# A change to a kernel

A Trainium2 kernel in Tile. Each change is traced through the code before it is run; then its result is given, and at the end why.

## The inputs

From the reference program:

~~~python
D_MODEL = 2048
BATCH = 1
SEQ = 512
DEPTH = 1
HEAD_DIM = 128
N_HEADS_A = D_MODEL // 256
N_KV_A = max(1, N_HEADS_A // 4)
N_HEADS_B = D_MODEL // 256
GRID_W = 64
NA_ROWS = 8
NA_COLS = 16
Q_BLOCK = 128
ROPE_THETA = 10000.0
ROPE_AXIS_DIM = HEAD_DIM // 2
D_FF = -(-(8 * D_MODEL) // (3 * 256)) * 256
NORM_EPS = 1e-6
IN_SPLITS = (
    N_HEADS_A * HEAD_DIM,
    N_KV_A * HEAD_DIM,
    N_KV_A * HEAD_DIM,
    N_HEADS_B * HEAD_DIM,
    N_HEADS_B * HEAD_DIM,
    N_HEADS_B * HEAD_DIM,
    D_MODEL,
    D_MODEL,
)
D_IN = sum(IN_SPLITS)
kernel_name = "hybrid_gqa_natten_gated_encoder_block"
_drawn_inputs = setup_inputs
def setup_inputs(seed: int = 0) -> dict:
    key = jax.random.key(seed)
    ks = jax.random.split(key, 20)
    f32 = jnp.float32
    D = D_MODEL
    def w(k, shape, fan_in):
        return jax.random.normal(k, shape, f32) * (fan_in ** -0.5)
    def gain(k, shape):
        return 1.0 + 0.05 * jax.random.normal(k, shape, f32)
    return {
        "x": jax.random.normal(ks[0], (BATCH, SEQ, D), f32),
        "c": jax.random.normal(ks[1], (BATCH, D), f32),
        "w_ada": w(ks[2], (DEPTH, D, 6 * D), D) * 0.5,
        "b_ada": 0.02 * jax.random.normal(ks[3], (DEPTH, 6 * D), f32),
        "norm1_w": gain(ks[4], (DEPTH, D)),
        "w_in": w(ks[5], (DEPTH, D, D_IN), D),
        "q_norm_w": gain(ks[6], (DEPTH, HEAD_DIM)),
        "k_norm_w": gain(ks[7], (DEPTH, HEAD_DIM)),
        "nat_rpb": 0.1 * jax.random.normal(ks[8], (DEPTH, N_HEADS_B, 2 * NA_ROWS - 1, 2 * NA_COLS - 1), f32),
        "w_oa": w(ks[9], (DEPTH, N_HEADS_A * HEAD_DIM, D), N_HEADS_A * HEAD_DIM),
        "w_ob": w(ks[10], (DEPTH, N_HEADS_B * HEAD_DIM, D), N_HEADS_B * HEAD_DIM),
        "w_out": w(ks[11], (DEPTH, D, D), D),
        "norm2_w": gain(ks[12], (DEPTH, D)),
        "w_ffn_gate": w(ks[13], (DEPTH, D, D_FF), D),
        "w_ffn_up": w(ks[14], (DEPTH, D, D_FF), D),
        "w_ffn_down": w(ks[15], (DEPTH, D_FF, D), D_FF),
        "final_w": gain(ks[16], (D,)),
    }
def setup_inputs(seed=0):
    import zlib
    import numpy as np
    out = dict(_drawn_inputs(seed))
    spreads = {}
    factors = {'b_ada': 3.074,
     'norm1_w': 8.0,
     'q_norm_w': 8.0,
     'k_norm_w': 8.0,
     'nat_rpb': 8.0,
     'norm2_w': 3.782}
    for name, (base, spread) in spreads.items():
        noise = np.random.default_rng([zlib.crc32(name.encode()), seed]).standard_normal(out[name].shape)
        drawn = base * np.exp(spread * noise) if base else spread * noise
        out[name] = __import__('jax').numpy.asarray(drawn.astype(out[name].dtype))
    for name, factor in factors.items():
        out[name] = (out[name] * factor).astype(out[name].dtype)
    return out
~~~

## The kernel

This version passes the check below. Parts that the changes do not touch are left out, as marked.

~~~python
import functools
import itertools
from contextlib import ExitStack
import numpy as np
import concourse.bass as bass
import concourse.tile as tile
from concourse import mybir
from concourse._compat import with_exitstack
from concourse.masks import make_identity
F32 = mybir.dt.float32
F32R = mybir.dt.float32r
AF = mybir.ActivationFunctionType
ALU = mybir.AluOpType
AX = mybir.AxisListType
P = 128
D = 2048
T = 512
NT = T // P
KT = D // P
HD = 128
GRID_W = 64
ROWS = T // GRID_W
WIN = 16
HALF = WIN // 2
DFF = 5632
FT = DFF // P
# ... lines 27 to 29 left out
QA, KA, VA, QB, KB, VB, GA, GB = 0, 1024, 1280, 1536, 2560, 3584, 4608, 6656
RPB_R, RPB_C = 2 * ROWS - 1, 2 * WIN - 1
TB_PAD = 240
TB_LEN = 945
TB_RUN = 720
# ... lines 35 to 43 left out
    col = (t % GRID_W).astype(np.float32)
# ... lines 45 to 65 left out
def encoder_block(ctx: ExitStack, tc, xp, c, vrows, w_mod, w_gmod, b_ada, w_in, q_norm_w, k_norm_w, tb,
                  w_oa, w_ob, w_out, w_gate, w_up, w_down, final_w, rope, wmask, out):
    nc = tc.nc
    V, S, G = nc.vector, nc.scalar, nc.gpsimd
    const = ctx.enter_context(tc.tile_pool(name="const", bufs=1))
    small = ctx.enter_context(tc.tile_pool(name="small", bufs=4))
# ... lines 72 to 74 left out
    wp = tc.alloc_tile_pool(name="wp", bufs=3, side="right")
    io = tc.alloc_tile_pool(name="io", bufs=3, side="right")
    wbufs = {"raw": 4, "w": 3, "pad": 0, "at": 0}
    def wtile(tag):
        at = wbufs["at"]
        return wp.tile([P, 1024 + wbufs["pad"]], F32R, tag=tag, name=tag, bufs=wbufs["w"])[:, at:at + 1024]
    dram = ctx.enter_context(tc.tile_pool(name="dram", bufs=1, space=bass.MemoryType.DRAM))
    def bank(tag):
        return ps.tile([P, 512], F32, tag=tag, name=tag, bufs={"mm": 4, "S": 2, "T": 1, "Y": 1}[tag])
# ... lines 84 to 90 left out
    def split(hi, lo, src, eng=V):
        ins = S.activation(hi, src, AF.Copy)
        if wbufs.get("pin"):
            tc.keep_in_program_order(ins)
        eng.tensor_sub(lo, src, hi)
    def pair(pool, tag, width, bufs):
        return (pool.tile([P, width], F32R, tag=tag + "h", name=tag + "h", bufs=bufs),
                pool.tile([P, width], F32R, tag=tag + "l", name=tag + "l", bufs=bufs))
    def mm3(o, lh, ll, rh, rl, start, stop, **kw):
        nc.tensor.matmul(o, lh, rh, start=start, stop=False, **kw)
        nc.tensor.matmul(o, lh, rl, start=False, stop=False, **kw)
        nc.tensor.matmul(o, ll, rh, start=False, stop=stop, **kw)
    def unit(w, k0, nk, c0, ncol, buf=()):
        pool, tag, bufs = buf or (wp, "raw", wbufs["raw"])
        raw = pool.tile([P, 1024], F32, tag=tag, name=tag, bufs=bufs)
# ... lines 106 to 108 left out
    def wsplit(w, k0, nk, c0, ncol, eng=V):
        raw, _ = unit(w, k0, nk, c0, ncol)
        hi, lo = wtile("whi"), wtile("wlo")
        split(hi[:, :nk * ncol], lo[:, :nk * ncol], raw, eng)
        v = lambda t: t[:, :nk * ncol].rearrange("p (k n) -> p k n", k=nk)
        return v(hi), v(lo)
    def raw_tile(name):
        return wp.tile([P, 1024], F32, tag="raw", name=name, bufs=wbufs["raw"])
    bg = []
    later = []
    between = []
# ... lines 120 to 122 left out
    def pump():
# ... lines 124 to 131 left out
    def form1(ws, c0, g, xs, banks, evac, eng=V):
        nk = 8 // g
        n = len(xs)
        for k0 in range(0, n, nk):
            m = min(nk, n - k0)
            for w, bs in zip(ws, banks):
                hi, lo = wsplit(w, k0, m, c0, g * P, eng)
                for kk in range(m):
                    xh, xl = xs[k0 + kk]
                    for j in range(g):
                        sl = slice(j * P, (j + 1) * P)
# ... lines 143 to 148 left out
    def form2(w, c0, xs, evac, r0=0, eng=V, tiles=range(NT), tags=("mm",) * NT):
        n = len(xs)
        banks = {i: bank(t) for i, t in zip(tiles, tags)}
        for k0 in range(0, n, 2):
            m = min(2, n - k0)
            hi, lo = wsplit(w, r0 + k0, m, c0, 512, eng)
            for kk in range(m):
                xh, xl = xs[k0 + kk]
                for i in tiles:
                    sl = slice(i * P, (i + 1) * P)
                    mm3(banks[i], xh[:, sl], xl[:, sl], hi[:, kk], lo[:, kk], k0 + kk == 0, k0 + kk == n - 1)
            step()
            pump()
        for i in tiles:
            evac(i, banks[i])
# ... lines 164 to 177 left out
    def square(src, acc):
        junk = io.tile([P, 512], F32, tag="io", name="junk")
        return S.activation(junk, src, AF.Square, accum_out=acc)
    def row_rstd(acc):
        ssq = small.tile([P, 1], F32, tag="ssq", name="ssq")
        V.reduce_sum(ssq, acc, axis=AX.X)
# ... lines 184 to 189 left out
    pin = tc.keep_in_program_order
# ... lines 191 to 200 left out
    vrow = io.tile([P, 512], F32, tag="io", name="vrow")[:112, :P]
# ... lines 202 to 224 left out
        V.tensor_scalar(b_s, b_s, 1.0, None, op0=ALU.add)
    abuf = []
    def gate_sums(g, q, acc):
        G.memset(acc, 0.0)
        col = (2 + 3 * g) * D + q * 512
        nc.sync.dma_start(acc[0:1, :], b_ada[:, col:col + 512])
        for k0 in range(0, KT, 2):
            _, r3 = unit(w_gmod, k0, 2, g * D + q * 512, 512, abuf)
            for e in range(2):
                tc.keep_in_program_order(V.scalar_tensor_tensor(
                    acc, r3[:, e], cact[:, k0 + e:k0 + e + 1], acc, op0=ALU.mult, op1=ALU.add))
            yield
    def gate_row(dst, q, acc, tag):
        hi, lo = (io.tile([P, 512], F32R, tag="io", name="ada_s") for _ in range(2))
        split(hi, lo, acc)
        y = bank(tag)
        nc.tensor.matmul(y, ones_r, hi, start=True, stop=False)
        nc.tensor.matmul(y, ones_r, lo, start=False, stop=True)
        o = io.tile([P, 512], F32, tag="io", name="ada_o")
        S.activation(o[0:1, :], y[0:1, :], AF.Copy)
        nc.sync.dma_start(dst[q], o[0:1, :])
    def gate1(q):
        acc = io.tile([P, 512], F32, tag="acc", name="acc", bufs=2)
# ... lines 248 to 252 left out
    def ada_mod(m, k, cb, to, pool, tag, bufs, mine=lambda ins: ins):
        s, b_s, nw, t, b_t = to
        y = small.tile([P, 2, 2], F32, tag="mod", name="mod")
        for j in range(2):
            r0 = (2 * m + 1 - j) * D + k * P
            for e in range(2):
                es = slice(e * 1024, (e + 1) * 1024)
                raw = pool.tile([P, 1024], F32, tag=tag, name="araw", bufs=bufs)
# ... lines 261 to 296 left out
        for _ in range(n):
# ... lines 298 to 315 left out
    def h_tile(k):
# ... lines 317 to 321 left out
        at = dict(scale=s1[:, k:k + 1], bias=t1[:, k:k + 1])
        S.activation(h[:, :T], tp, AF.Identity, **at)
        hf = io.tile([P, T], F32, tag="io", name="hf")
# ... lines 325 to 327 left out
    def kv_w(k, n):
        hi, lo = wsplit(w_in, k, n, KA, 512)
        wkv.update({k + e: (hi[:, e], lo[:, e]) for e in range(n)})
    def kv_mm(k):
        for i in range(NT):
            sl = slice(i * P, (i + 1) * P)
# ... lines 334 to 338 left out
    def block(c0, b, i, ws, ks, a0, k):
        sl = slice(i * P, (i + 1) * P)
# ... lines 341 to 346 left out
    def group_w(c0, a0, k):
        ws = {}
        for k0 in range(a0, k + 1, 2):
            m = min(2, k + 1 - k0)
            hi, lo = wsplit(w_in, k0, m, c0, 512)
# ... lines 352 to 356 left out
    kqw = [wtile(t) for t in ("whi", "wlo")]
# ... lines 358 to 360 left out
    A, B = (QA, GA), (GA + 512, GA + 1024, GA + 1536)
# ... lines 362 to 374 left out
    for m, (ks, work, sums, tiles) in enumerate(stages):
        ahead = []
        if m == 1:
            c0, a0, k = B[0], 0, 1
            ws = group_w(c0, a0, k)
# ... lines 380 to 387 left out
        for groups, a0, k in work:
            for c0 in groups:
                if m == 0:
                    ws = {0: wq} if c0 == QA else group_w(c0, a0, k)
                elif not (ahead and n == 0):
                    ws = group_w(c0, a0, k)
                for i in range(4):
# ... lines 395 to 400 left out
                    acc = accs[c0][i]
# ... lines 402 to 420 left out
    def gates(dst, base, j0, j1, eng=V):
# ... lines 422 to 431 left out
            junk = io.tile([P, 512], F32, tag="io", name="junk")[:, :HD]
            S.activation(junk, src[:, h * HD:(h + 1) * HD], AF.Square, accum_out=acc[:, h:h + 1])
    def norm_rope(src, nh, i, r, w, dst):
# ... lines 435 to 438 left out
        for h in range(nh):
            hs = slice(h * HD, (h + 1) * HD)
# ... lines 441 to 448 left out
        hi, lo = (d.rearrange("p (h t) -> p h t", h=nh)[:, :, i * P:(i + 1) * P] for d in dst)
# ... lines 450 to 453 left out
        for i, src in enumerate(srcs):
# ... lines 455 to 468 left out
    for i in range(NT):
        v = st(F32R)
        vA.append((v[:, :256], v[:, 256:]))
        split(*vA[i], kv[i][:, 256:])
    y_d = [dram.tile([P, T], F32, name=f"y{h}") for h in range(16)]
    def keep_y(h, yb):
        o = io.tile([P, T], F32, tag="y", name="yo", bufs=2)
        S.activation(o, yb, AF.Copy)
        nc.scalar.dma_start(y_d[h], o)
    def softmax(pool, src, scale, w, bufs=2):
        mx = small.tile([P, 1], F32, tag="mx", name="mx")
        V.reduce_max(mx, src, axis=AX.X)
# ... lines 481 to 483 left out
        S.activation(e, src, AF.Exp, bias=mx, scale=scale, accum_out=sm)
        rs = small.tile([P, 1], F32, tag="rs", name="rs")
        V.reciprocal(rs, sm)
        if w == T:
            S.activation(e, e, AF.Copy, scale=rs)
        else:
            V.tensor_scalar(e, e, rs, None, op0=ALU.mult)
        return e
    def att_a(h, q, j, kv):
        kh, kl = (t[:, kv * T:(kv + 1) * T] for t in kT)
        vs = slice(kv * HD, (kv + 1) * HD)
        pts = []
        for i in range(NT):
            if i % 2 == 0:
                pts.append(pair(p_a, "pt", 2 * T, 3))
            sl = slice(j * T + i * P, j * T + (i + 1) * P)
            sc = bank("S")
            mm3(sc, q[0][:, sl], q[1][:, sl], kh, kl, True, True)
            e = softmax(p_a, sc, SCALE, T)
            tp = bank("T")
            for k in range(NT):
                nc.tensor.transpose(tp[:, k * P:(k + 1) * P], e[:, k * P:(k + 1) * P], ident)
            hi, lo = (t.rearrange("p (k q) -> p k q", k=NT)[:, :, i % 2 * P:(i % 2 + 1) * P] for t in pts[-1])
            split(hi, lo, tp.rearrange("p (k q) -> p k q", k=NT))
        yb = bank("Y")
        for n, pt in enumerate(pts):
            ys = yb[:, n * 256:(n + 1) * 256]
            for k in range(NT):
                ks = slice(k * 256, (k + 1) * 256)
                mm3(ys, vA[k][0][:, vs], vA[k][1][:, vs], pt[0][:, ks], pt[1][:, ks], k == 0, k == NT - 1)
# ... lines 514 to 516 left out
    q = pair(p_a, "q", 4 * T, 1)
    for i, r in enumerate(rstds(q1, 4)):
        between.extend((None, functools.partial(norm_rope, q1[i], 4, i, r, nw["q"], q)))
# ... lines 520 to 524 left out
    g1_d = [dram.tile([1, 512], F32, name=f"g1d{q}") for q in range(4)]
    g2_d = [dram.tile([1, 512], F32, name=f"g2d{q}") for q in range(4)]
    p_ar = tc.alloc_tile_pool(name="p_ar", bufs=1, side="right")
    abuf[:] = [p_ar, "araw", 2]
    bg.extend(ada_mod(1, k, cb, (s2, b_sc2, n2, t2, b_sh2), *abuf) for k in range(KT))
    bg.extend(gate1(q) for q in range(4))
    gates(sg_b, GB, 4, 12)
    p_b = tc.alloc_tile_pool(name="p_b", bufs=1, side="right")
    msk = p_b.tile([P, 7 * P], F32, name="msk")
    nc.sync.dma_start(msk, wmask)
    KR = [(0, 2), (0, 3), (1, 4), (2, 4)]
    MS = [3 * P, 0, 0, 5 * P]
    def bias_of(h):
        raw = p_b.tile([P, 768], F32, tag="braw", name="braw", bufs=1)[:, :TB_RUN]
        for cc in range(WIN):
            o = (WIN - 1 - cc) * RPB_R
            nc.sync.dma_start(raw[cc * ROWS:(cc + 1) * ROWS, :], tb[h * ROWS:(h + 1) * ROWS, o:o + TB_RUN])
        bm = p_b.tile([P, 7 * P], F32, tag="bm", name="bm", bufs=2)
        r3 = raw.rearrange("p (c r) -> p c r", r=RPB_R)
        for o, b0, nb in ((0, 0, 3), (3, 1, 2), (5, 0, 2)):
            sl = slice(o * P, (o + nb) * P)
            G.tensor_add(bm[:, sl].rearrange("p (c r) -> p c r", r=ROWS),
                         r3[:, b0 * WIN:(b0 + nb) * WIN, :ROWS],
                         msk[:, sl].rearrange("p (c r) -> p c r", r=ROWS))
        return bm
    def att_b(h, q, k, v, vs):
        bm = bias_of(h)
        pt = [t.rearrange("p (k q) -> p k q", k=NT) for t in pair(p_b, "pt", NT * T, 1)]
        for i in range(NT):
            sl = slice(i * P, (i + 1) * P)
            k0, k1 = KR[i]
            w = (k1 - k0) * P
            sc = bank("S")
            ks = slice(k0 * P, k1 * P)
            mm3(sc[:, :w], q[0][:, sl], q[1][:, sl], k[0][:, ks], k[1][:, ks], True, True)
            s = p_b.tile([P, 384], F32, tag="sb", name="sb", bufs=2)[:, :w]
            V.scalar_tensor_tensor(s, sc[:, :w], SCALE, bm[:, MS[i]:MS[i] + w], op0=ALU.mult, op1=ALU.add)
            e = softmax(p_b, s, 1.0, w, 3)
            tp = bank("T")
            for j in range(k1 - k0):
                nc.tensor.transpose(tp[:, j * P:(j + 1) * P], e[:, j * P:(j + 1) * P], ident)
            split(pt[0][:, k0:k1, sl], pt[1][:, k0:k1, sl], tp[:, :w].rearrange("p (k q) -> p k q", q=P))
        yb = bank("Y")
        qr = {0: (0, 2), 1: (0, 3), 2: (1, 4), 3: (2, 4)}
        for n, kk in enumerate((1, 2, 0, 3)):
            a, b = qr[kk]
            qs = slice(a * P, b * P)
            mm3(yb[:, qs], v[kk][0][:, vs], v[kk][1][:, vs], pt[0][:, kk, qs], pt[1][:, kk, qs],
                n == 0, n == NT - 1, skip_group_check=True)
        keep_y(8 + h, yb)
        pump()
    for half in range(2):
        v = [pair(p_b, "v", 512, NT) for _ in range(NT)]
        form2(w_in, VB + half * 512, hT, lambda i, b: split(*v[i], b))
        for hp in range(2):
            h0 = half * 4 + hp * 2
            qk = [pair(p_b, "qk", T, 6) for _ in range(4)]
            form1([w_in], QB + h0 * HD, 2, hT, [[bank("mm"), bank("mm")]], lambda w, j, b: split(*qk[j], b))
            form1([w_in], KB + h0 * HD, 2, hT, [[bank("mm"), bank("mm")]], lambda w, j, b: split(*qk[2 + j], b))
            for j in range(2):
                att_b(h0 + j, qk[j], qk[2 + j], v, slice((hp * 2 + j) * HD, (hp * 2 + j + 1) * HD))
    p_b.release()
    p_y = tc.alloc_tile_pool(name="p_y", bufs=1, side="right")
    yT = [pair(p_y, f"y{k}", T, 1) for k in range(KT)]
    for h in range(KT):
        yr = p_y.tile([P, T], F32, tag="yr", name="yr", bufs=2)
        nc.sync.dma_start(yr, y_d[h])
        split(*yT[h], yr)
    gates(sg_b, GB, 12, KT)
    p_cb.release()
    p_h.release()
    gpool = tc.alloc_tile_pool(name="gpool", bufs=1, side="left")
    gate = gpool.tile([P, D], F32, name="gate1")
    p_m = tc.alloc_tile_pool(name="p_m", bufs=1, side="left")
    mT = [pair(p_m, f"m{k}", T, 1) for k in range(KT)]
    def gated(src, dst):
        def evac(w, j, b):
            g = io.tile([P, T], F32, tag="io", name="g")
            nc.sync.dma_start(g, src[j])
            S.activation(g, g, AF.Sigmoid)
            o = p_y.tile([P, T], F32, tag="o", name="o", bufs=4)
            V.tensor_mul(o, g, b)
            dst.append(o)
        return evac
    for j in range(0, KT, 2):
        ma, mb = [], []
        form1([w_oa], j * P, 2, yT[:8], [[bank("mm"), bank("mm")]], gated(sg_a[j:], ma))
        form1([w_ob], j * P, 2, yT[8:], [[bank("mm"), bank("mm")]], gated(sg_b[j:], mb))
        for e in range(2):
            V.tensor_add(ma[e], ma[e], mb[e])
            split(*mT[j + e], ma[e])
    x2_d = dram.tile([P, NT, D], F32, name="x2d")
    sqp = [small.tile([P, 2, 4], F32, tag=f"sq{n}", name=f"sq{n}", bufs=1) for n in range(2)]
    sq2 = [sqp[i // 2][:, i % 2] for i in range(NT)]
    x2, n3, p_r, p_z = [], [], None, None
    def switch():
        nonlocal wp, io, p_r, p_z
        while bg:
            pump()
        p_y.release()
        abuf.clear()
        p_ar.release()
        io.release()
        wp.release()
        wp = tc.alloc_tile_pool(name="wf", bufs=1, side="right", reuse_waits="tile")
        io = tc.alloc_tile_pool(name="io2", bufs=3, side="right", reuse_waits="tile")
        wbufs.update(raw=5, w=5, pad=64)
        p_z = tc.alloc_tile_pool(name="p_z", bufs=1, side="right", reuse_waits="tile")
# ... lines 633 to 644 stand in the diff
            o = io.tile([P, 512], F32, tag="io", name="ro")
            V.tensor_mul(o, b, g[:, cs])
            eng.tensor_add(x2[i][:, cs], x2[i][:, cs], o)
            if ssq:
                square(x2[i][:, cs], ssq[i][:, cc:cc + 1])
            if keep is not None:
                nc.sync.dma_start(keep[:, i, cs], x2[i][:, cs])
# ... lines 652 to 657 stand in the diff
    BANK = {1: "mm", 2: "mm", 3: "mm", 5: "mm", 6: "S", 7: "S", 4: "Y"}
    def form_pool(name, side):
        return tc.alloc_tile_pool(name=name, bufs=1, side=side, reuse_waits="tile")
    def half(t, n=2):
        return t.rearrange("p (a q n) -> p a q n", q=2, n=256) if n == 2 else t.rearrange("p (q n) -> p q n", q=2)
    def split7(parts, tiles, kinds):
        d = {}
        for (src, views), (hi, lo), rs in zip(parts, tiles, kinds):
            split(hi, lo, src)
# ... lines 667 to 673 stand in the diff
            rt.append((raw, r3[:, :, :256], r3[:, :, 256:]))
        (_, b11, b12), (r1, b21, b22) = rt
        ta = wp.tile([P, 1024], F32, tag="ta", name="ta", bufs=2)
        tb = wp.tile([P, 1024], F32, tag="tb", name="tb", bufs=1)
        t1, t2_ = (half(ta)[:, a] for a in range(2))
        t3, t4 = (half(tb)[:, a] for a in range(2))
# ... lines 680 to 686 stand in the diff
        g0 = [t[:, :512].rearrange("p (q n) -> p q n", q=2) for t in hl[0]]
        return split7(((b11, (lambda t: t,)), (r1, (col(0), col(1))), (ta, (blk(0), blk(1))), (tb, (blk(0), blk(1)))),
                      [g0] + hl[1:], HALVES[0])
    def group7(wsrc, xs, order, dst):
        bk = {r: bank(BANK[r]) for r in ORDER}
        for n, s in enumerate(order):
            w = wsrc(s)
            for r in ORDER:
                (wh, wl), (xh, xl) = w[r], xs[s][r]
                for q in range(2):
                    for c in range(2):
                        o = bk[r][:, c * 256:(c + 1) * 256]
                        cs = slice(c * P, (c + 1) * P)
                        first, last = n == 0 and q == 0 and c == 0, n == len(order) - 1 and q == 1
                        mm3(o, wh[:, q, cs], wl[:, q, cs], xh[:, q], xl[:, q], first, last, skip_group_check=True)
        p = {r: b.rearrange("p (c n) -> p c n", c=2) for r, b in bk.items()}
        (d11, d12), (d21, d22) = dst
        with tc.high_priority():
            p1 = io.tile([P, 512], F32, tag="io", name="p1").rearrange("p (c n) -> p c n", c=2)
            S.activation(p1, p[1], AF.Copy)
            V.tensor_add(d11, p[2], p1)
            V.tensor_add(d21, p[6], p1)
            V.tensor_add(d12, p[5], d21)
            V.tensor_add(d12, p[3], d12)
            V.tensor_add(d21, p[7], d21)
            V.tensor_add(d22, p[5], d21)
            V.tensor_sub(d21, d21, p[4])
    SU = KT // 4
    FU = FT // 4
    turn = itertools.cycle("SST")
    blk = lambda t: t.rearrange("p (q n) -> p q n", q=2)
    hx = {s: {} for s in range(SU)}
    eo = {}
    def h2_half(s, t, e, tiles):
        eo[s, t] = e
        for a in range(2):
            tp = bank(next(turn))
            for q in range(2):
                k = 4 * s + 2 * a + q
                for i in range(2 * t, 2 * t + 2):
                    src = n3[i][:, (k - 12) * P:(k - 11) * P] if k >= 12 else x2[i][:, k * P:(k + 1) * P]
                    nc.tensor.transpose(tp[:, q * 256 + i % 2 * P:q * 256 + i % 2 * P + P], src, ident)
            for q in range(2):
                k = 4 * s + 2 * a + q
                dst, src = e[:, a * 512 + q * 256:a * 512 + (q + 1) * 256], tp[:, q * 256:(q + 1) * 256]
                if q:
                    V.tensor_scalar(dst, src, s2[:, k:k + 1], t2[:, k:k + 1], op0=ALU.mult, op1=ALU.add)
                else:
                    S.activation(dst, src, AF.Identity, scale=s2[:, k:k + 1], bias=t2[:, k:k + 1])
        for a, r, (hi, lo) in zip(range(2), ((1, 2), ("21", 4))[t], tiles):
            split(hi, lo, e[:, a * 512:(a + 1) * 512])
            hx[s][r] = (blk(hi), blk(lo))
    def normed(n):
        ssq = small.tile([P, 2], F32, tag="ssq2", name="ssq2")
        V.reduce_sum(ssq, sqp[n], axis=AX.X)
        r = rsqrt_mean(ssq, D, 2)
        for c0, c1 in ((0, 512), (512, 1536), (1536, D)):
            for j in range(2):
                i = 2 * n + j
                src = x2[i][:, c0:c1]
                dst = n3[i] if c1 == D else src
                if j:
                    S.activation(dst, src, AF.Copy, scale=r[:, j:j + 1])
                else:
# ... lines 751 to 756 stand in the diff
        normed(pr[0] // 2)
    def early(s):
        e = p_z.tile([P, 1024], F32, tag="ze", name="ze") if s == 0 else raw_tile("eo")
        h2_half(s, 0, e, [two(p_z, f"z{s}{a}") for a in range(2)])
    last_group((0, 1))
    wu = {}
    def w_units(s):
        wbufs["at"] = 16
        for e in range(2):
            wu[s, e] = wsplit(w_gate, 4 * s + 2 * e, 2, 0, 512)
    between.extend((None, None, None, None, lambda: early(0), None, None, lambda: (w_units(0), early(1))))
    last_group((2, 3))
    p_m.release()
    gpool.release()
    f_a = form_pool("f_a", "left")
    fb = {}
    xt2 = {(s, n): [f_a.tile([P, 1024], F32R, tag=f"x{s}{n}{t}", name=f"x{s}{n}{t}") for t in "hl"]
           for s in range(SU - 1) for n in (2, 3) if (s, n) != (2, 3)}
    def s_forms(s):
        e0, e1 = eo.pop((s, 0)), eo.pop((s, 1))
        a11, a12, a21, a22 = e0[:, :512], e0[:, 512:], e1[:, :512], e1[:, 512:]
        sa = wp.tile([P, 1024], F32, tag="ta", name="sa", bufs=2)
        sb = wp.tile([P, 1024], F32, tag="tb", name="sb", bufs=1)
        V.tensor_add(sa[:, :512], a21, a22)
        V.tensor_sub(sa[:, 512:], sa[:, :512], a11)
        G.tensor_sub(sb[:, :512], a11, a21)
        G.tensor_sub(sb[:, 512:], a12, sa[:, 512:])
        for n, src, rs in ((2, sa, (5, 6)), (3, sb, (7, 3))):
            if (s, n) not in xt2:
                xt2[s, n] = [(f_a if s < SU - 1 else fb[0]).tile([P, 1024], F32R, tag=f"x{s}{n}{t}", name=f"x{s}{n}{t}")
                             for t in "hl"]
            hi, lo = xt2[s, n]
            split(hi, lo, src)
            for j, r in enumerate(rs):
                hx[s][r] = (blk(hi[:, j * 512:(j + 1) * 512]), blk(lo[:, j * 512:(j + 1) * 512]))
    banks = [bank("mm") for _ in range(4)]
    def classical(s, t, part=(0, 1)):
        for f2 in part:
            for e in range(2):
                hi, lo = wu[s, e]
                xh, xl = hx[s][((1, 2), ("21", 4))[t][e]]
                for q in range(2):
                    for f in (2 * f2, 2 * f2 + 1):
                        fs = slice(f * P, (f + 1) * P)
                        first, last = (s, e, q, t) == (0, 0, 0, 0), (s, e, q) == (SU - 1, 1, 1)
                        mm3(banks[f][:, t * 256:(t + 1) * 256], hi[:, q, fs], lo[:, q, fs], xh[:, q], xl[:, q],
                            first, last, skip_group_check=True)
    def p21(s):
        if s < 2:
            t = f_a.tile([P, 1024], F32R, tag=f"x23{'hl'[s]}", name=f"p21{s}")
            return t[:, :512], t[:, 512:]
        at, wbufs["at"] = wbufs["at"], 0
        t = [wtile(t)[:, :512] for t in ("whi", "wlo")]
        wbufs["at"] = at
        return t
    def second(s):
        b = two(f_a, f"x{s}b") if s < SU - 1 else fb[1]
        h2_half(s, 1, raw_tile("eo"), [p21(s), b])
    def both(s):
        h2_half(s, 0, raw_tile("eo"), [two(f_a, f"x{s}{a}") for a in range(2)])
        if s == SU - 1:
            t = p_z.tile([P, 1024], F32R, tag="ze", name="z3")
            fb[1] = t[:, :512], t[:, 512:]
        second(s)
    w_units(1)
    classical(0, 0)
    classical(1, 0, (0,))
    second(0)
    classical(1, 0, (1,))
    second(1)
    classical(0, 1)
    s_forms(0)
    both(2)
    classical(1, 1)
    s_forms(1)
    w_units(2)
    both(3)
    p_r.release()
    fb[0] = form_pool("f_b", "right")
    classical(2, 0)
    classical(2, 1)
    w_units(3)
    classical(3, 0)
    classical(3, 1)
    s_forms(2)
    s_forms(3)
    ff_d = [dram.tile([P, 2048], F32, name=f"ffd{n}") for n in range(FU)]
    c_p = form_pool("c", "right")
# ... lines 845 to 863 stand in the diff
        for w in (w_gate, w_up):
            wbufs["at"] = next(offsets)
            c, v = c_tile()
            cs.append(c)
            if n == 0 and w is w_gate:
                for f in range(4):
# ... lines 870 to 878 stand in the diff
        if n < FU - 1:
# ... lines 880 to 974 stand in the diff
            b = bank("mm")
# ... lines 976 to 984 stand in the diff
                S.activation(col(cc), col(cc), AF.Copy, scale=r)
            else:
                V.tensor_scalar(col(cc), col(cc), r, None, op0=ALU.mult)
        for e in range(2):
            (nc.scalar if e else nc.sync).dma_start(out[i * P:(i + 1) * P, e * 1024:(e + 1) * 1024], y[e])
    p_fl.release()
    p_f.release()
    p_c.release()
    io.release()
    wp.release()
def kernel(x, c, w_ada, b_ada, norm1_w, w_in, q_norm_w, k_norm_w, nat_rpb, w_oa, w_ob, w_out, norm2_w,
           w_ffn_gate, w_ffn_up, w_ffn_down, final_w):
    import concourse.bacc as bacc
    from concourse.bass_utils import run_bass_kernel_spmd
    f = np.ascontiguousarray
    nh = nat_rpb.shape[1]
    flat = np.asarray(nat_rpb)[0].transpose(0, 2, 1).reshape(nh, -1)
    tb = np.zeros((nh, ROWS, TB_LEN), nat_rpb.dtype)
    for r in range(ROWS):
        tb[:, r, TB_PAD - 7 + r:TB_PAD - 7 + r + RPB_R * RPB_C] = flat
    tb = tb.reshape(nh * ROWS, TB_LEN)
    sh1, sc1, gm1, sh2, sc2, gm2 = np.split(np.asarray(w_ada[0]), 6, axis=1)
    b = np.asarray(b_ada)
    vrows = np.concatenate([np.asarray(a).reshape(-1, P) for a in (c, norm1_w, norm2_w, b[:, 0:2 * D], b[:, 3 * D:5 * D])])
    arrays = {
        "xp": token_order(np.asarray(x)[0]), "c": f(c), "vrows": vrows, "w_mod": f(np.concatenate([m.T for m in (sh1, sc1, sh2, sc2)])), "w_gmod": f(np.concatenate([gm1, gm2], axis=1)),
        "b_ada": f(b_ada),
        "w_in": f(w_in[0]), "q_norm_w": f(q_norm_w), "k_norm_w": f(k_norm_w), "tb": tb,
        "w_oa": f(w_oa[0]), "w_ob": f(w_ob[0]), "w_out": f(w_out[0]),
        "w_gate": f(w_ffn_gate[0]), "w_up": f(w_ffn_up[0]), "w_down": f(w_ffn_down[0]), "final_w": f(final_w),
        "rope": rope_tables(), "wmask": window_masks(),
    }
    nc = bacc.Bacc("TRN2", target_bir_lowering=False, num_devices=1, dynamic_dma_scratch_size=1024)
    aps = {n: nc.dram_tensor(f"in_{n}", a.shape, mybir.dt.from_np(a.dtype), kind="ExternalInput").ap()
           for n, a in arrays.items()}
    out = nc.dram_tensor("out_0", (T, D), F32, kind="ExternalOutput").ap()
    with tile.TileContext(nc) as tc:
        encoder_block(tc, **aps, out=out)
    r = run_bass_kernel_spmd(nc, [{f"in_{n}": a for n, a in arrays.items()}], core_ids=[0])
    return grid_order(np.asarray(r.results[0]["out_0"]))[None]
~~~

## The check

Each version is built for the chip and then run in the instruction-level simulator with its race detector on. The run must end, and the outputs must be finite and agree with the reference within bounds. A version can fail by a data race, a semaphore race, a deadlock, NaN or inf, wrong values, a read of memory that it has not written, or a refusal by the build. The simulator fills memory that was never written with NaN and refuses most reads of bytes that still belong to an earlier tile. Tile gives a tile its slot at its first write; tiles of one tag take their slots in the order in which the code first writes them, while other ready work may be reordered; a deadlock over slots is found when the kernel is built.

## Change 1, to the kernel above

~~~diff
--- before.py
+++ after.py
@@ -633,12 +633,28 @@
         p_r = tc.alloc_tile_pool(name="p_r", bufs=1, side="right", reuse_waits="tile")
         x2.extend(p_r.tile([P, D], F32, tag=f"x{i}", name=f"x{i}") for i in range(NT))
         n3.extend(p_r.tile([P, 512], F32, tag=f"n{i}", name=f"n{i}") for i in range(NT))
+        bg.append(gate2())
     def load_x():
         rows(gate, g1_d)
         for i in range(NT):
             nc.sync.dma_start(x2[i], xp[i * P:(i + 1) * P, :])
     between.extend((None, switch))
     between.extend((load_x,))
+    between.extend((pump,) * 12)
+    odd = False
+    def gate2():
+        abuf[:] = [wp, "ta", 2]
+        acc = wp.tile([P, 1024], F32, tag="tb", name="acc2", bufs=1)
+        acc = [acc[:, e * 512:(e + 1) * 512] for e in range(2)]
+        for q in range(4):
+            for n, _ in enumerate(gate_sums(1, q, acc[q % 2])):
+                if q and n == 2:
+                    gate_row(g2_d, q - 1, acc[(q - 1) % 2], "mm" if odd else "Y")
+                yield
+        yield
+        yield
+        gate_row(g2_d, 3, acc[1], "Y")
+        yield
     def residual(cc, g, ssq, eng, keep=None):
         cs = slice(cc * 512, (cc + 1) * 512)
         def evac(i, b):
@@ -652,6 +668,7 @@
         return evac
     OTHER = ("S", "S", "T", "Y")
     for cc in range(3):
+        odd = cc % 2
         form2(w_out, cc * 512, mT, residual(cc, gate, sq2, G, x2_d), tags=OTHER if cc % 2 else ("mm",) * NT)
     ORDER = (1, 2, 3, 5, 6, 7, 4)
     HALVES = ((1,), (2, 3), (5, 6), (7, 4)), ((1,), (2, 4), (5, 6), (7, 3))
@@ -667,7 +684,7 @@
             for r, v in zip(rs, views):
                 d[r] = (v(hi), v(lo))
         return d
-    def wforms(w, k0, c0):
+    def wforms(w, k0, c0, plus=False):
         rt = []
         for a in range(2):
             raw, r3 = unit(w, k0 + 2 * a, 2, c0, 512)
@@ -680,7 +697,7 @@
         V.tensor_sub(t1, b12, b11)
         V.tensor_sub(t2_, b22, t1)
         V.tensor_sub(t3, b22, b12)
-        V.tensor_sub(t4, t2_, b21)
+        V.tensor_sub(t4, *((b21, t2_) if plus else (t2_, b21)))
         hl = [[wtile(t) for t in ("whi", "wlo")] for _ in range(4)]
         col = lambda e: lambda t: t.rearrange("p (q n) -> p q n", q=2)[:, :, e * 256:(e + 1) * 256]
         blk = lambda e: lambda t: half(t)[:, e]
@@ -751,6 +768,7 @@
                     V.tensor_scalar(dst, src, r[:, j:j + 1], None, op0=ALU.mult)
     def two(pool, tag):
         return [pool.tile([P, 512], F32R, tag=tag + t, name=tag + t) for t in "hl"]
+    odd = False
     def last_group(pr):
         form2(w_out, 3 * 512, mT, lambda i, b: residual(3, gate, sq2, V if i % 2 else G, x2_d)(i, b), tiles=pr,
               tags=("mm", "mm") if pr[0] else ("S", "S"))
@@ -845,19 +863,47 @@
     def c_tile():
         c = c_p.tile([P, 2048], F32, tag="c", name="c", bufs=3)
         return c, c.rearrange("p (a t q n) -> p a t q n", a=2, t=2, q=2)
-    pair0 = []
-    def first_pair(s):
-        if s == SU - 1:
-            wbufs["at"] = 0
-            raw = raw_tile("ffr")
-            nc.sync.dma_start(raw, ff_d[0][:, :1024])
-            pair0.extend((wtile("whi"), wtile("wlo")))
-            split(*pair0, raw)
+    xs_d = {}
+    pieces = []
+    def x_forms(n, get):
+        def out(j, *srcs):
+            at, wbufs["at"] = wbufs["at"], 0
+            hl = [wtile(t)[:, :512 * len(srcs)] for t in ("whi", "wlo")]
+            wbufs["at"] = at
+            for m, src in enumerate(srcs):
+                split(*(t[:, m * 512:(m + 1) * 512] for t in hl), src)
+            xs_d[n, j] = [dram.tile([P, 512 * len(srcs)], F32, name=f"xs{n}{j}{t}") for t in "hl"]
+            for d, t in zip(xs_d[n, j], hl):
+                nc.sync.dma_start(d, t.bitcast(F32))
+        a11, a21, a12, a22 = (get()[:, m * 512:(m + 1) * 512] for m in range(4))
+        out(0, a11, a12)
+        yield
+        out(1, a22)
+        V.tensor_add(a22, a21, a22)
+        V.tensor_sub(a21, a11, a21)
+        yield
+        V.tensor_sub(a11, a22, a11)
+        out(2, a22, a11)
+        yield
+        V.tensor_sub(a12, a12, a11)
+        out(3, a21, a12)
+        yield
+    def piece():
+        while pieces:
+            try:
+                return next(pieces[0])
+            except StopIteration:
+                pieces.pop(0)
     def gated_out(n, cs):
         for a in range(2):
             sl = slice(a * 1024, (a + 1) * 1024)
             V.tensor_mul(cs[1][:, sl], cs[1][:, sl], cs[0][:, sl])
-        nc.sync.dma_start(ff_d[n], cs[1])
+        if n in UNITS[0][1:]:
+            pieces.append(x_forms(n, lambda: cs[1]))
+        else:
+            nc.sync.dma_start(ff_d[n], cs[1])
+    UNITS = (0, 1, 2, 3, 4), (5, 6, 7, 8, 9)
+    PLAIN = 0, 5, 8
     offsets = itertools.cycle((13, 19, 22, 16))
     for n in range(FU):
         cs = []
@@ -870,9 +916,7 @@
                     S.activation(v[:, f // 2, :, f % 2], banks[f].rearrange("p (t n) -> p t n", t=2), AF.Silu)
                 continue
             dst = (v[:, 0, 0], v[:, 1, 0]), (v[:, 0, 1], v[:, 1, 1])
-            src = lambda s: wforms(w, 4 * s, n * 512)
-            if n == FU - 1 and w is w_up:
-                src = lambda s: (wforms(w, 4 * s, n * 512), first_pair(s))[0]
+            src = lambda s: (wforms(w, 4 * s, n * 512), s % 2 and piece())[0]
             group7(src, hx, range(SU), dst)
             if w is w_gate:
                 S.activation(c, c, AF.Silu)
@@ -880,95 +924,182 @@
             gated_out(n, cs)
     f_a.release()
     p_f = form_pool("p_f", "left")
-    p_c = p_fl = g2 = None
+    p_fl = p_c = None
     last_c = cs
+    slots = {}
+    S_SLOT = 1024, 512, 1024, 1024
+    SLOTS = ("left", 13, (1024, 1024)), ("left", 6, S_SLOT), ("left", 3, S_SLOT), ("last", 58, S_SLOT), ("last", 3, S_SLOT)
+    def in_slot(n, j, dtype=F32R, name=None):
+        at, pad, widths = SLOTS[n]
+        pool = p_f if at == "left" else p_fl
+        if n not in slots:
+            slots[n] = pool.tile([P, pad], F32, name=f"pad{n}")
+        return [pool.tile([P, widths[j]], dtype, tag=f"s{n}{j}{t}", name=name or f"s{n}{j}{t}") for t in "hl"]
     def end_gate():
-        nonlocal x2, g2, p_c, p_fl
+        nonlocal p_c, p_fl
         gated_out(FU - 1, last_c)
         c_p.release()
         fb[0].release()
         p_z.release()
         p_c = form_pool("p_c", "right")
-        x2 = [p_c.tile([P, D], F32, name=f"xr{i}") for i in range(NT)]
-        g2 = p_c.tile([P, D], F32, name="g2")
         p_fl = form_pool("p_fl", "left")
-        abuf[:] = [wp, "ta", 2]
-        acc = wp.tile([P, 1024], F32, tag="tb", name="acc2", bufs=1)
-        acc2.extend(acc[:, q % 2 * 512:(q % 2 + 1) * 512] for q in range(4))
-        bg.extend(gate_sums(1, q, acc2[q]) for q in range(4))
-    acc2 = []
-    def gate2(q):
-        gate_row(g2_d, q, acc2[q], "mm")
-        nc.sync.dma_start(g2[:, q * 512:(q + 1) * 512], g2_d[q].partition_broadcast(P).rearrange("p o d -> p (o d)"))
-    def merge(c, i):
-        cs = slice(c * 1024, (c + 1) * 1024)
-        t = wp.tile([P, 1024], F32, tag="ta", name="xs", bufs=2)
-        nc.sync.dma_start(t, x2_d[:, i, cs])
-        V.tensor_mul(x2[i][:, cs], x2[i][:, cs], g2[:, cs])
-        V.tensor_add(x2[i][:, cs], x2[i][:, cs], t)
-    class Tokens:
-        def __init__(self, t):
-            self.t = t
-        def __getitem__(self, ix):
-            t, c = divmod(ix[1].start // P, 2)
-            return self.t[:, t, c * P:(c + 1) * P]
-    class FF:
-        def __init__(self, u0, n):
-            self.u0, self.n, self.pairs = u0, n, {}
-        def __len__(self):
-            return 4 * self.n
-        def pair(self, j):
-            if j not in self.pairs and j == self.u0 == 0:
-                self.pairs[0] = pair0
-            if j not in self.pairs:
-                n, a = divmod(j, 2)
-                raw = raw_tile("ffr")
-                nc.sync.dma_start(raw, ff_d[self.u0 + n][:, a * 1024:(a + 1) * 1024])
-                pool, tag = (p_f, f"f{j}") if j < 9 and self.n > 1 else (p_fl, f"l{j}")
-                hl = [pool.tile([P, 1024], F32R, tag=tag + t, name=tag + t) for t in "hl"]
-                split(*hl, raw)
-                self.pairs[j] = hl
-            return self.pairs[j]
-        def __getitem__(self, k):
-            j, q = divmod(k, 2)
-            return tuple(Tokens(half(t)[:, :, q]) for t in self.pair(j))
+    def cd_tile():
+        return p_c.tile([P, 2048], F32, tag="cd", name="cd", bufs=1)
+    class Unit:
+        def __init__(self, n, slot):
+            self.n, self.slot, self.x = n, slot, None
+        def load(self):
+            if self.n in PLAIN:
+                self.x = []
+                for a in range(2):
+                    raw = raw_tile("ffr")
+                    nc.sync.dma_start(raw, ff_d[self.n][:, a * 1024:(a + 1) * 1024])
+                    hl = in_slot(self.slot, a if self.slot == 0 else 2 * a)
+                    split(*hl, raw)
+                    self.x.append([t.rearrange("p (t q n) -> p t q n", t=2, q=2) for t in hl])
+            else:
+                self.x = {}
+                for j, rs in enumerate(((1, 2), (4,), (5, 6), (7, 3))):
+                    hl = in_slot(self.slot, j)
+                    for t, d in zip(hl, xs_d[self.n, j]):
+                        nc.sync.dma_start(t.bitcast(F32), d)
+                    for m, r in enumerate(rs):
+                        self.x[r] = [blk(t[:, m * 512:(m + 1) * 512]) for t in hl]
+        def matmuls(self, cg, bk, begun, last):
+            cols = cg * 512
+            if self.n in PLAIN:
+                ws = [wsplit(w_down, 4 * self.n + 2 * a, 2, cols, 512) for a in range(2)]
+                for t, e, r in ((0, 0, 2), (0, 1, 3), (1, 1, "T"), (1, 0, 4)):
+                    for a, q, c in itertools.product(range(2), repeat=3):
+                        x = [v[:, t, q, c * P:(c + 1) * P] for v in self.x[a]]
+                        w = [v[:, q, e * 256:(e + 1) * 256] for v in ws[a]]
+                        mm3(bk[r][:, c * 256:(c + 1) * 256], *x, *w, r not in begun, r == "T" and last[r] is self and a == q == 1,
+                            skip_group_check=True)
+                        begun.add(r)
+            else:
+                w = wforms(w_down, 4 * self.n, cols, True)
+                for r in ORDER:
+                    for q, c in itertools.product(range(2), repeat=2):
+                        x = [v[:, q, c * P:(c + 1) * P] for v in self.x[r]]
+                        mm3(bk[r][:, c * 256:(c + 1) * 256], *x, *(v[:, q] for v in w[r]), r not in begun,
+                            last[r] is self and q == 1, skip_group_check=True)
+                        begun.add(r)
+    def down_group(units, cg, dst, after):
+        bk = {r: bank(BANK[r]) for r in ORDER}
+        bk["T"] = bank("T")
+        begun = set()
+        last = {r: units[-1] for r in ORDER}
+        last["T"] = [u for u in units if u.n in PLAIN][-1]
+        for m, u in enumerate(units):
+            if u.x is None:
+                u.load()
+            u.matmuls(cg, bk, begun, last)
+            after(m)
+        p = {r: b.rearrange("p (c n) -> p c n", c=2) for r, b in bk.items()}
+        with tc.high_priority():
+            c = dst()
+            cv = c.rearrange("p (i n) -> p i n", i=NT)
+            (d11, d12), (d21, d22) = ([cv[:, 2 * t:2 * t + 2, e * 256:(e + 1) * 256] for e in range(2)] for t in range(2))
+            p1 = io.tile([P, 512], F32, tag="io", name="p1").rearrange("p (c n) -> p c n", c=2)
+            S.activation(p1, p[1], AF.Copy)
+            V.tensor_add(d11, p[2], p1)
+            V.tensor_add(d21, p[6], p1)
+            V.tensor_add(d12, p[5], d21)
+            V.tensor_add(d12, p[3], d12)
+            V.tensor_add(d21, p[7], d21)
+            V.tensor_add(d22, p[5], d21)
+            V.tensor_add(d22, p["T"], d22)
+            V.tensor_add(d21, p[4], d21)
+        return c
+    part_d = [dram.tile([P, 2048], F32, name=f"part{q}") for q in range(4)]
+    x3_d = [dram.tile([P, 2048], F32, name=f"x3{q}") for q in range(3)]
+    units = [Unit(n, m) for m, n in enumerate(UNITS[0])]
+    def first_unit(m):
+        if m == 0:
+            end_gate()
+    def next_forms(n):
+        def get():
+            c = cd_tile()
+            nc.sync.dma_start(c, ff_d[n])
+            return c
+        pieces.append(x_forms(n, get))
+    wbufs["at"] = 0
+    forms = iter(n for n in UNITS[1] if n not in PLAIN)
+    for cg in range(4):
+        if cg:
+            next_forms(next(forms))
+        c = down_group(units, cg, cd_tile, (lambda m: (m > 0 and piece(), m == 2 and piece())) if cg else first_unit)
+        nc.sync.dma_start(part_d[cg], c)
+    units = [Unit(n, (0, 1, 2, 3, 4)[m]) for m, n in enumerate(UNITS[1])]
     f0 = 40
     wl = {}
-    fw = []
-    def last_w(j):
+    fw, g2, xl10 = [], [], []
+    x3 = {}
+    def last_w(j, slot, part):
         cc, k = divmod(j, 2)
         raw, _ = unit(w_down, f0 + 2 * k, 2, cc * 512, 512)
-        wl[cc, k] = [p_f.tile([P, 1024], F32R, tag=f"f{j}{t}", name=f"lw{j}{t}") for t in "hl"]
+        wl[cc, k] = in_slot(slot, part)
         split(*wl[cc, k], raw)
+    def last_x():
+        for a in range(2):
+            raw = raw_tile("ffr")
+            nc.sync.dma_start(raw, ff_d[FU - 1][:, a * 1024:(a + 1) * 1024])
+            hl = in_slot(0, a)
+            split(*hl, raw)
+            xl10.append([t.rearrange("p (t q n) -> p t q n", t=2, q=2) for t in hl])
+    def g2_load():
+        for j, w in enumerate(in_slot(3, 3, F32)):
+            for e in range(2):
+                q = 2 * j + e
+                nc.sync.dma_start(w[:, e * 512:(e + 1) * 512], g2_d[q].partition_broadcast(P).rearrange("p o d -> p (o d)"))
+                g2.append(w[:, e * 512:(e + 1) * 512])
     def load_fw():
-        for j, t in enumerate("hl"):
-            w = p_f.tile([P, 1024], F32, tag=f"f8{t}", name=f"fw{j}")
+        for j, w in enumerate(in_slot(4, 0, F32)):
             nc.sync.dma_start(w, final_w[j * 1024:(j + 1) * 1024].partition_broadcast(P))
-            fw.append(w)
-    def pin(on):
-        wbufs["pin"] = on
-    chunks = [FF(0, 5), FF(5, 5), FF(10, 1)]
-    hooks = {
-        (0, 0): {1: end_gate, 3: lambda: pin(False)},
-        (0, 1): {2: lambda: gate2(0), 9: lambda: gate2(1)},
-        (0, 3): {1: lambda: gate2(2), 2: lambda: chunks[1].pair(0), 4: lambda: chunks[1].pair(1), 6: lambda: gate2(3)},
-        (1, 0): {1 + 2 * i: functools.partial(merge, 0, i) for i in range(NT)},
-        (1, 1): {1 + 2 * i: functools.partial(merge, 1, i) for i in range(NT)},
-        (1, 2): {1: lambda: chunks[2].pair(0), 3: lambda: chunks[2].pair(1)},
-        (1, 3): {1 + j: functools.partial(last_w, j) for j in range(8)} | {9: load_fw},
-    }
-    pin(True)
-    for n, xs in enumerate(chunks[:2]):
-        for cc in range(4):
-            between.extend(hooks.get((n, cc), {}).get(u) for u in range(10))
-            cs = slice(cc * 512, (cc + 1) * 512)
-            first = lambda i, b: S.activation(x2[i][:, cs], b, AF.Copy)
-            tags = OTHER if cc % 2 else ("mm",) * NT if n or cc else ("T", "mm", "mm", "mm")
-            form2(w_down, cc * 512, xs, first if n == 0 else residual(cc, g2, None, G), r0=20 * n, tags=tags)
-    xs = [chunks[2][k] for k in range(4)]
+            fw.extend((w[:, :512], w[:, 512:]))
+    def x3_load(keys, places):
+        for (i, cc), t in zip(keys, places):
+            x3[i, cc] = t
+            nc.sync.dma_start(t, x3_d[cc][:, i * 512:(i + 1) * 512])
+    quarters = lambda ts: [t[:, e * 512:(e + 1) * 512] for t in ts for e in range(2)]
+    x3_keys = [(i, cc) for i in range(NT) for cc in range(3)]
+    def freed(m):
+        if m == 0:
+            last_x()
+        elif m in (1, 2):
+            for j, part in enumerate((0, 2, 3)):
+                last_w(3 * (m - 1) + j, m, part)
+            x3_load(x3_keys[2 * (m - 1):2 * m], in_slot(m, 1, F32))
+        elif m == 3:
+            for j, part in enumerate((0, 2)):
+                last_w(6 + j, 3, part)
+            x3_load(x3_keys[4:6], in_slot(3, 1, F32))
+    for cg in range(4):
+        if cg == 1:
+            g2_load()
+        c = down_group(units, cg, cd_tile, freed if cg == 3 else lambda m: None)
+        if cg == 0:
+            gq = io.tile([P, 512], F32, tag="io", name="gq")
+            nc.sync.dma_start(gq, g2_d[0].partition_broadcast(P).rearrange("p o d -> p (o d)"))
+        else:
+            gq = g2[cg]
+        for h in range(2):
+            hs = slice(h * 1024, (h + 1) * 1024)
+            c2 = c[:, hs].rearrange("p (i n) -> p i n", i=2)
+            ra, rx = raw_tile("ra"), raw_tile("rx")
+            nc.sync.dma_start(ra, part_d[cg][:, hs])
+            nc.sync.dma_start(rx.rearrange("p (i n) -> p i n", i=2), x2_d[:, 2 * h:2 * h + 2, cg * 512:(cg + 1) * 512])
+            V.tensor_add(c[:, hs], c[:, hs], ra)
+            V.tensor_mul(c2, c2, gq.unsqueeze(1).to_broadcast([P, 2, 512]))
+            (G if cg < 3 else V).tensor_add(c[:, hs], c[:, hs], rx)
+        if cg < 3:
+            nc.sync.dma_start(x3_d[cg], c)
+    load_fw()
+    x3_load(x3_keys[6:], quarters(in_slot(4, 2, F32)) + quarters(in_slot(4, 3, F32)))
+    x3.update({(i, 3): c[:, i * 512:(i + 1) * 512] for i in range(NT)})
     sq3 = [small.tile([P, 4], F32, tag=f"sq3{i}", name=f"sq3{i}", bufs=1) for i in range(NT)]
     for i in range(NT):
-        sl = slice(i * P, (i + 1) * P)
+        t, ts = i // 2, slice(i % 2 * P, (i % 2 + 1) * P)
         y = [raw_tile("yo") for _ in range(2)]
         col = lambda cc: y[cc // 2][:, cc % 2 * 512:(cc % 2 + 1) * 512]
         for cc in range(4):
@@ -976,9 +1107,12 @@
             for k in range(4):
                 hi, lo = wl[cc, k // 2]
                 ks = slice(k % 2 * 512, (k % 2 + 1) * 512)
-                mm3(b, xs[k][0][:, sl], xs[k][1][:, sl], hi[:, ks], lo[:, ks], k == 0, k == 3)
-            residual(cc, g2, sq3, V)(i, b)
-            V.tensor_mul(col(cc), x2[i][:, cc * 512:(cc + 1) * 512], fw[cc // 2][:, cc % 2 * 512:(cc % 2 + 1) * 512])
+                mm3(b, *(v[:, t, k % 2, ts] for v in xl10[k // 2]), hi[:, ks], lo[:, ks], k == 0, k == 3)
+            o = io.tile([P, 512], F32, tag="io", name="ro")
+            V.tensor_mul(o, b, g2[cc])
+            V.tensor_add(x3[i, cc], x3[i, cc], o)
+            square(x3[i, cc], sq3[i][:, cc:cc + 1])
+            V.tensor_mul(col(cc), x3[i, cc], fw[cc])
         r = row_rstd(sq3[i])
         for cc in range(4):
             if cc % 2:
~~~

### Trace

1. Hunks in order.
 - `switch` appends `gate2()` to `bg`. `between` gets twelve `pump`. `gate2` uses tags "ta" and "tb" of the new `wp`, the io tag, bank "mm" or "Y", and `g2_d`.
 - `odd` is set around the `w_out` groups.
 - `wforms` gains `plus`, which flips the sign of t4.
 - `first_pair` goes. `x_forms`, `piece`, `xs_d`, `UNITS` and `PLAIN` arrive. `gated_out` queues forms for units 1 to 4. `src` calls `piece` on odd s.
 - The down projection is rewritten: `in_slot` tiles in p_f and p_fl, tag "cd" (bufs=1) in p_c, `Unit`, `down_group` on eight banks, `part_d`, `x3_d`, `next_forms`.
 - The last loop reads `xl10`, `wl`, `g2`, `x3` and `fw`.

2. `gate2` timing, taking `step` to pop one entry and `pump` to advance one generator (their bodies are left out). In `form2` for cc=0, unit 0 takes None, unit 1 runs `switch` and then pump gives next 1, and unit 2 runs `load_x` and then next 2. Units 3 to 7 give two each, reaching 12. For cc=1, seven queued pumps plus eight reach 27; for cc=2, eight reach 35. The generator has 32 + 2 + 1 yields, so `gate_row(g2_d, 3, ...)` falls on next 35, before `last_group`. The "tb" accumulator is finished before `s_forms` and `wforms` use "tb".

3. Do its banks collide with the group in progress? `gate_row` falls on nexts 11, 19, 27 and 35. Next 11 has odd=0 and takes "Y" while cc=0 holds "mm". Nexts 19 and 27 are in cc=1 and take "mm" while that group holds S, S, T, Y. Next 35 takes "Y" while cc=2 holds "mm", after cc=1 evacuated its Y. The sums alternate `acc[q % 2]`; the row for q-1 is emitted at n == 2 of q, ahead of the memset for q+1 into the same half. The closure `wp` is rebound by `switch` before the generator body starts. Nothing fails here.

4. Algebra. With a11, a21, a12, a22 at m = 0..3 of layout (a t q n), `x_forms` writes (a11, a12), a22, (S1, S2) and (S3, S4) for S1=a21+a22, S3=a11-a21, S2=S1-a11, S4=a12-S2. `load` maps them to (1,2), (4,), (5,6), (7,3). The weight side gives 2, 3 = b21, b22; 5, 6 = t1, t2; 7, 4 = t3, t4. With `plus`, t4 is b21 - t2, so product 4 is added, as `V.tensor_add(d21, p[4], d21)` does. Plain units put their C11 in bank 2, C12 in 3, C22 in "T" and C21 in 4; each of those banks feeds only that output block. Values agree.

5. PSUM flags: `begun` marks one start per bank, and groups touch disjoint 256-column halves. The Trainium skill's PSUM page says a first-matmul flag clears the bits of the whole bank and that later matmuls overwrite where the bit is clear. One start at c=0 therefore serves c=1 also. Tag counts are mm 4 (1, 2, 3, 5), S 2 (6, 7), Y (4), T 1: eight banks, within bufs.

6. Pieces during the FFN. For n=1, `gated_out` queues `x_forms(1, lambda: cs[1])`. Group n=2 calls `piece` at s=1, 3 for both gate and up: four calls for four yields. The "c" tiles rotate over three slots: n=1's up tile sits in slot 0 and is next wanted by n=3's gate tile, after all four pieces. `wforms` holds four whi and the piece one more, matching w=5; the earlier four are freed by earlier matmuls. No cycle is seen.

7. DRAM copies: `nc.sync.dma_start(d, t.bitcast(F32))` moves F32 to F32. The DMA page ties casts to GpSimd, and the bitcast on both sides keeps this a plain copy. Every `xs_d[n, j]` is written whole before `load` reads it.

8. Space, in bytes per partition:
 - p_f: 73,856 (16,384 + 2 × 28,672 + pads of 128)
 - p_fl: 57,632
 - p_c: 8,192
 - wf: 20,480 + 43,520 + 8,192 + 4,096 = 76,288
 - io2: 6,144

 These sum to 222,112. The removed layout gives 73,728 + 24,576 + 40,960 + 76,288 + 6,144 = 221,696. Growth is 416 bytes. The limit is 229,376 less the 1,024 of scratch, which leaves at most 6,240 for const, small and edge. Their sizes are partly in left-out lines, so the total cannot be formed.

9. Slots of the down units. Unit 0 loads into p_f; `end_gate` runs at m=0 and allocates p_fl before units 3 and 4 load. In the second pass plain unit 5 uses slot 0, and plain unit 8 uses slot 3 with j = 0 and 2, both 1024 wide. Shapes match.

10. Now `next_forms`, first reached at cg=1 with n=6. Its source is
 `c = cd_tile()`, `nc.sync.dma_start(c, ff_d[n])`, `return c`,
 and `x_forms` takes its four views with
 `a11, a21, a12, a22 = (get()[:, m * 512:(m + 1) * 512] for m in range(4))`.
 How often is `get` called? The call stands in the element expression of the generator, so it is evaluated for m = 0, 1, 2 and 3: four calls. For units 1 to 4, `lambda: cs[1]` returns the same tile each time and nothing is lost. For `next_forms` each call makes a new tile of tag "cd" and starts a full 8 KiB-per-partition load.

11. Run that by hand. Tile c0 (a11) is written by the first DMA and takes the only slot once cg=0's output tile has gone to `part_d[0]`. Tile c1 (a21) is first written by the second DMA and needs that slot. c0 gives it up after its last accessor. Those accessors are `out(0, a11, a12)`, `V.tensor_sub(a21, a11, a21)`, `V.tensor_sub(a11, a22, a11)`, `out(2, a22, a11)` and `V.tensor_sub(a12, a12, a11)`, all later in the code. `V.tensor_sub(a21, a11, a21)` reads c1's data as well as c0's. So c1's DMA waits for c0's release, and that release waits for an instruction that needs c1's DMA. Likewise `tensor_sub(a12, a12, a11)` ties c2 to c0.

12. Could something open the cycle? `return p_c.tile([P, 2048], F32, tag="cd", name="cd", bufs=1)` gives one slot, and no other tag is involved. Reordering other ready work frees nothing, because c0's readers need c1. The four DMAs precede every reader in the code, and tiles of one tag are first written in code order. The generator does run: at cg=1 the `after` lambda calls `piece()` at m=1, twice at m=2, and at m=3 and m=4, and `pieces[0]` is then the generator for n=6.

13. The tail: `x3` has keys for cc 0..2 from `x3_load` plus (i, 3) from the last `c`. `g2` has four quarters, `fw` four. `wl` is filled for j = 0..7 (three, three, two). `gq` serves cg=0 before `g2_load`. Nothing is missing there.

14. Weighing. The gate rows, the algebra, the banks and the FFN pieces hold on the printed lines. Space carries a small residual doubt. The fault of steps 10 and 11 is met on every schedule: four "cd" tiles must live together in one slot. The forecast is that slot allocation finds instructions waiting on one another while the kernel is built, before any value is computed.

Verdict before the run: it deadlocks (chance of passing: 4 in 100).

### Result

The version deadlocked.

~~~text
DeadlockException: Deadlock detected!
Tile s33h_24293 (needed by I-24295, InstDMACopy from kernel.py::1054) is waiting for a slot of tag 's33h' (without tag= or offset=, a tile's tag is its name) of pool 'p_fl' (bufs=1); all of that tag's slots are held by s33h_21532.
Tile s33l_24294 (needed by I-24297, InstDMACopy from kernel.py::1054) is waiting for a slot of tag 's33l' (without tag= or offset=, a tile's tag is its name) of pool 'p_fl' (bufs=1); all of that tag's slots are held by s33l_21533.
Tile cd_22013 (needed by I-22014, InstDMACopy from kernel.py::1023) is waiting for a slot of tag 'cd' (without tag= or offset=, a tile's tag is its name) of pool 'p_c' (bufs=1); all of that tag's slots are held by cd_22011.
Tile raw_22417 (needed by I-22418, InstDMACopy from kernel.py::107) is waiting for a slot of tag 'raw' (without tag= or offset=, a tile's tag is its name) of pool 'wf' (bufs=5); all of that tag's slots are held by raw_22160, raw_22162, raw_22281, raw_22283, raw_22411.
Tile tb_22286 (needed by I-22289, InstTensorTensor from kernel.py::699) is waiting for a slot of tag 'tb' (without tag= or offset=, a tile's tag is its name) of pool 'wf' (bufs=1); all of that tag's slots are held by tb_22165.
If the tiles on a line above must be live at the same time, raise bufs= for their tag or give some of them another tag.
  line 1155, in kernel: with tile.TileContext(nc) as tc:
~~~

## Trying a fix

Steps 10 and 11 found it: `cd_22013` waits at line 1023, in `next_forms`, for the one "cd" slot held by `cd_22011`. The s33h, s33l, raw and tb lines likely stand behind it. One `get()` per generator is needed; raising bufs would keep four redundant loads.

~~~diff
--- before.py
+++ after.py
@@ -876,5 +876,6 @@
             for d, t in zip(xs_d[n, j], hl):
                 nc.sync.dma_start(d, t.bitcast(F32))
-        a11, a21, a12, a22 = (get()[:, m * 512:(m + 1) * 512] for m in range(4))
+        whole = get()
+        a11, a21, a12, a22 = (whole[:, m * 512:(m + 1) * 512] for m in range(4))
         out(0, a11, a12)
         yield
~~~

Each form generator now takes one "cd" tile. Its four pieces end at m=3, before `down_group` makes the output tile, so the single slot passes forward in code order. Units 1 to 4 still view `cs[1]`. No space is added. The s33 tiles wait only for the first pass, since plain unit 8 uses parts 0 and 2. A hidden fault in values or a race remains possible, but a pass is likely. Chance of passing: 83 in 100.

The patched version passed the check.

The run confirms one load as the cure: the build gets through and the outputs agree, though the patched version was not run on a chip. It cures the fault and gives up nothing of the change. "four redundant loads" miscounts: of four loads three were redundant. "Each form generator now takes one "cd" tile" holds only for `next_forms`. The patch changes no other line, and no other printed line shows the slip.

## Why change 1 failed

The rule comes from the code: a call in the element expression of a generator runs once per element, and tiles of one tag that must be live at the same time each need a slot of it. Before the change nothing was at risk, since neither `x_forms` nor tag "cd" existed. For units 1 to 4 the repeated call is harmless, because `lambda: cs[1]` returns one tile.

On a chip. The build stops while the instructions are being ordered, so no program exists and nothing reaches a chip.

The trace in hindsight. Steps 10 to 12 decided it, and they hold; the message confirms the tag and the pool `p_c`. The byte sums of step 8 recount to 222,112 and 221,696, a growth of 416, and the next counts of 11, 19, 27 and 35 for the gate rows also recount. Step 2 rested on left-out bodies of `step` and `pump`, stated as an assumption. Step 8 left the total open because const and small are partly unprinted; the patched version, which keeps the same pools, settles that doubt, and its outputs bear out the algebra and the banks as far as the check goes. Step 7 is wrong in a detail: the bitcast stands on the SBUF side of each copy alone, and the DRAM side is F32 by its allocation, so the copy is still a plain one.

To carry over. When a generator expression or comprehension slices the result of a call, count how often the call runs for each callable passed in. If it allocates a tile, compare the number of those tiles that must be live at once, because one instruction needs them or because the last use of one waits for another, with the `bufs` of that tag.
